# A change to a kernel

A Trainium2 kernel in Tile. Each change is traced through the code before it is run; then its result is given, and at the end why.

## The inputs

From the reference program:

~~~python
D_MODEL = 1024
BATCH = 1
SEQ = 512
DEPTH = 2
HG_HEADS = 4
HG_DIM = 128
HG_WIDTH = HG_HEADS * HG_DIM
HG_CHUNK = 64
NSA_HEADS = 8
NSA_KV_HEADS = 2
NSA_GROUP = NSA_HEADS // NSA_KV_HEADS
NSA_DIM = 64
NSA_WIDTH = NSA_HEADS * NSA_DIM
NSA_KV_WIDTH = NSA_KV_HEADS * NSA_DIM
CMP_LEN = 32
CMP_STRIDE = 16
CMP_HIDDEN = 256
SLC_LEN = 64
SLC_TOP = 16
SLC_QBLOCK = 32
WINDOW = 512
SWA_QBLOCK = 128
N_BRANCH = 3
MIX_WIDTH = HG_WIDTH + NSA_WIDTH
D_FF = ((8 * D_MODEL + 3 * 256 - 1) // (3 * 256)) * 256
ROPE_THETA = 10000.0
RMS_EPS = 1e-6
NEG = -1e30
FORCED_SCORE = 1e9
IN_SPLITS = (HG_WIDTH, HG_WIDTH, HG_WIDTH, HG_WIDTH, NSA_WIDTH,
             NSA_KV_WIDTH, NSA_KV_WIDTH, NSA_KV_WIDTH, NSA_KV_WIDTH, NSA_KV_WIDTH, NSA_KV_WIDTH,
             NSA_HEADS * N_BRANCH)
IN_WIDTH = sum(IN_SPLITS)
IN_SPLIT_POINTS = tuple(int(v) for v in np.cumsum(IN_SPLITS)[:-1])
DEPTH_2 = 1
HEAD_DIM = 64
FOX_HEADS = 8
FOX_WIDTH = FOX_HEADS * HEAD_DIM
DIFF_HEADS = 4
def setup_inputs(seed=0):
    out = dict(first_inputs(seed))
    for name, value in second_inputs(seed + 1).items():
        if name != "x":
            out[name + "_2"] = value
    return out
def setup_inputs(seed=0):
    import zlib
    import numpy as np
    out = dict(_drawn_inputs(seed))
    spreads = {}
    factors = {'hg_lb_logits': 5.621,
     'q_gain': 4.261,
     'k_gain': 4.115,
     'cmp_pe_k': 3.168,
     'g_mix_2': 3.455,
     'b_fgate_2': 4.58,
     'lambda_q2_2': 3.255,
     'lambda_k2_2': 8.0,
     'g_diff_sub_2': 7.875,
     'g_cross_2': 8.0,
     'g_mem_2': 8.0,
     'g_ffn_2': 2.915,
     'b_group_2': 8.0,
     'b_expert_2': 8.0,
     'g_final_2': 2.757}
    for name, (base, spread) in spreads.items():
        noise = np.random.default_rng([zlib.crc32(name.encode()), seed]).standard_normal(out[name].shape)
        drawn = base * np.exp(spread * noise) if base else spread * noise
        out[name] = __import__('jax').numpy.asarray(drawn.astype(out[name].dtype))
    for name, factor in factors.items():
        out[name] = (out[name] * factor).astype(out[name].dtype)
    return out
~~~

## The kernel

This version passes the check below. Parts that the changes do not touch are left out, as marked.

~~~python
import math
import numpy as np
import concourse.bass as bass
import concourse.tile as tile
from concourse import mybir
from concourse._compat import with_exitstack
F32 = mybir.dt.float32
F32R = mybir.dt.float32r
BF = mybir.dt.bfloat16
I32 = mybir.dt.int32
AF = mybir.ActivationFunctionType
OP = mybir.AluOpType
# ... lines 13 to 20 stand in the diff
D = 1024
DEPTH = 2
FF = 2816
NE = 32
CAP = 64
NEG = -1.0e30
_CONST_COLS = {}
_EARLY = ("rot", "blk64", "cmpmask", "vblk", "lmask", "cos", "sin", "sgn", "freq")
def _constants():
    cols, parts, at = _CONST_COLS, [], 0
    def add(name, a):
        nonlocal at
        a = np.asarray(a, np.float32).reshape(128, -1)
        cols[name] = (at, a.shape[1])
        at += a.shape[1]
        parts.append(a)
    p = np.arange(128)
    add("ident", np.eye(128))
# ... lines 39 to 56 left out
    for i, h in enumerate((1, 2, 4, 8, 16, 32)):
        tc_ = np.arange(64)
        t = (tc_ // h) * 2 * h + h + tc_ % h
        same = p[:, None] // (2 * h) == t[None, :] // (2 * h)
# ... lines 61 to 84 left out
    a, at = [], 0
# ... lines 86 to 101 left out
def _col(v):
    return v.reshape(-1, 128).T
def _params(x):
    cols, parts, at = _PAR_COLS, [], 0
# ... lines 106 to 111 left out
    for l in range(DEPTH):
# ... lines 113 to 118 left out
        for w in "kv":
            add(f"pe_{w}{l}", np.tile(x[f"cmp_pe_{w}"][l].T, (2, 1)))
# ... lines 121 to 126 left out
    wr = np.concatenate([x["w_group_2"][0], x["w_expert_2"][0]], 1)
    add("w_route", wr.reshape(8, 128, 36).transpose(1, 0, 2))
# ... lines 129 to 137 left out
def _layout(inp):
    x = {k: np.asarray(v) for k, v in inp.items()}
    o = {}
    o["xT"] = np.ascontiguousarray(x["x"][0].T.reshape(8, 128, T).transpose(1, 0, 2))
    o["memT"] = np.ascontiguousarray(x["mem_2"][0].T.reshape(8, 128, 256).transpose(1, 0, 2))
# ... lines 143 to 151 left out
    o["g_final"] = x["g_final_2"].reshape(1, D)
# ... lines 153 to 155 left out
    for l in range(DEPTH):
# ... lines 157 to 164 left out
        wo.append(np.concatenate([_flat(_chunks(x["w_out"][l][a:a + 512], range(0, D, 128))) for a in (0, 512)]))
        f = x["w_ffn_in"][l]
        fi.append(_chunks(f, [s for j in range(22) for s in (128 * j, FF + 128 * j)]))
        fo.append(_flat(_chunks(x["w_ffn_out"][l], range(0, D, 128))))
# ... lines 169 to 177 left out
    o["bbr"] = np.ascontiguousarray(np.stack([_flat(_chunks(x[n][0], range(0, D, 128))) for n in ("w_branch_a_2", "w_branch_b_2")]))
    o["bwo"] = np.ascontiguousarray(_chunks(x["w_out_2"][0], range(0, D, 128)))
# ... lines 180 to 183 left out
    o["co"] = np.ascontiguousarray(x["w_co_2"][0].reshape(2, 128, D))
    o["coT"] = np.ascontiguousarray(x["w_co_2"][0].T.reshape(8, 128, 256).transpose(1, 0, 2))
# ... lines 186 to 192 left out
class Net:
    def __init__(self, tc, aps):
        self.tc, self.nc, self.a = tc, tc.nc, aps
    def tile(self, shape, dt, name):
        return self.sb.tile(shape, dt, name=name, bufs=CAPS.get(name, 1))
# ... lines 198 to 202 left out
    def gate(self, t, gate):
        self.nc.gpsimd.tensor_copy(t[:CAP, :1], gate[:CAP, :1])
    def tt(self, out, a, b, op, eng=None):
        (eng or self.nc.vector).tensor_tensor(out, a, b, op=op)
    def split(self, hi, lo, src, scale=None):
        nc = self.nc
        if scale is None:
            nc.scalar.activation(hi, src, AF.Copy)
            nc.vector.tensor_tensor(lo, src, hi.bitcast(F32), op=OP.subtract)
        else:
            nc.scalar.activation(hi, src, AF.Copy, scale=scale)
            nc.vector.scalar_tensor_tensor(lo, src, scale, hi.bitcast(F32), op0=OP.mult, op1=OP.subtract)
    def wload(self, ap, width, lane=""):
        nc = self.nc
        if lane:
# ... lines 218 to 221 left out
            wh, wl = [self.tile([128, 1024], F32R, name=n) for n in ("fwh", "fwl")]
        else:
# ... lines 224 to 228 left out
            wh, wl = [x[:, j + i % 2] for j in (0, 2)]
# ... lines 230 to 239 left out
    def tmp(self):
        return self.tile([128, 512], F32, name="tmp")
    def hx(self):
        return self.mmT("lev")
    def mmT(self, name="mm"):
        return self.pp.tile([128, 512], F32, name=name, bufs=PSUM_BUFS[name])
    def c(self, name):
        at, n = _CONST_COLS[name]
        if name in _EARLY:
            at -= self.const.shape[1]
            return self.const2[:, at:at + n]
        return self.const[:, at:at + n]
    def p(self, name):
        at, n = _PAR_COLS[name]
        return self.par[:, at:at + n]
    def eps(self, i):
        at, n = _CONST_COLS["eps"]
        return self.const[:, at + i:at + i + 1]
    def wstream(self, ap, lane=""):
        n = ap.shape[0]
        for i in range(n):
            wh, wl = self.wload(ap[i], 1024, lane)
# ... lines 262 to 269 left out
    def norm(self, src, gain, n=512, pfx="x", spread=True):
# ... lines 271 to 288 left out
        if spread:
            rstd = self.rstd if n == 512 else self.tile([128, n], F32, name=pfx + "rstd")
            pb = self.mmT("X")
# ... lines 292 to 294 left out
    def sums(self, ps, sq, ones, nb, w=1, rows=slice(0, 128)):
        for b in range(nb):
            self.nc.tensor.matmul(ps[:, b * w:b * w + w], sq[rows, b * 128:b * 128 + 128], ones, start=True, stop=True)
    def rows(self, r):
# ... lines 299 to 301 left out
        nc.tensor.transpose(ps[:n, :128], r, self.c("ident"))
        t = self.tile([8, 128], F32, name="rT")[:n]
# ... lines 304 to 308 left out
    def spread_pe(self, ps, r, nb, rows=128, stride=1, at=0):
# ... lines 310 to 312 left out
            nc.vector.tensor_scalar(d[:, b * 128:b * 128 + 128], self.c("ident"), r[:, b * stride:b * stride + 1], None, op0=OP.mult)
        nc.tensor.matmul(ps[at:at + rows, :nb * 128], self.c("ones")[:, :rows], d[:, :nb * 128], start=True, stop=True)
    def spread(self, out, d, nb, at=0, stride=1):
# ... lines 316 to 322 left out
        x = self.tile([128, 8], F32, name="rsx")[:p, :n]
        y = self.tile([128, 8], I32, name="rsy")[:p, :n]
        t = self.tile([128, 8], F32, name="rst")[:p, :n]
        nc.vector.tensor_scalar(x, ms, scale, eps, op0=OP.mult, op1=OP.add)
# ... lines 327 to 334 left out
    def tokens(self, ap, ntile, kper, n, xs, rtok, nb, evac, lane=""):
        pss = [self.mmT("tok") for b in range(nb)]
        for i in range(ntile):
            wh, wl = self.wload(ap[i], kper * n, lane)
# ... lines 339 to 372 left out
        nc.scalar.activation(x, ps, AF.Copy, scale=gain)
# ... lines 374 to 379 left out
        t = self.tile([128, 8], F32, name="hr")
        self.tt(t.rearrange(v, h=2), ms.rearrange(v, h=2), rt, OP.mult)
        self.tt(t.rearrange(v, h=2), t.rearrange(v, h=2), rt, OP.mult)
        self.rsqrt(r, t, scale, eps)
        self.tt(r.rearrange(v, h=2), r.rearrange(v, h=2), rt, OP.mult)
    def nsa_k(self, ps, gain, cos, sin, rtok):
# ... lines 386 to 388 left out
        nc.scalar.activation(x, ps, AF.Copy, scale=gain)
# ... lines 390 to 392 left out
        pb = self.mmT("X")
# ... lines 394 to 396 left out
        return self.k_stack(x, into=self.tile([128, 2, 2, 512], F32R, name="KK"))
# ... lines 398 to 406 left out
        tt = self.tile([128, 2, 512], F32R, name="T")
# ... lines 408 to 421 left out
                kh, kl = [self.tile([128, n], F32R, name=m) for m in ("KH", "KL")]
# ... lines 423 to 430 left out
    def scores(self, tq, kk, qb, n, mask, extra=None):
        nc = self.nc
        S = self.mmT("S")
# ... lines 434 to 441 left out
    def p_tiles(self, widths=(128, 256, 384, 512), name="P"):
        P = self.tile([128, sum(widths)], F32, name=name)
        return [P[:, sum(widths[:i]):sum(widths[:i + 1])] for i in range(len(widths))]
    def softmax_rows(self, Ps, scores, scale=None, gate=None):
        nc = self.nc
        nb = CAPS["sb"]
        for q0 in range(0, 4, nb):
            st = self.tile([128, 4, 4], F32, name="st")[:, :, :nb]
            for i in range(nb):
                n = 128 * (q0 + i + 1)
                S = scores(q0 + i, n)
# ... lines 453 to 457 left out
                nc.scalar.activation(Ps[q0 + i], S[:, :n], AF.Exp, bias=b, scale=1.0 if scale is None else scale[q0 + i],
                                     accum_out=st[:, 1, i:i + 1])
# ... lines 460 to 464 left out
    def softmax(self, P, S, n, scale=None):
        nc = self.nc
        st = self.tile([128, 4], F32, name="st")
# ... lines 468 to 475 left out
    def transposed(self, Ps, causal=True, two=True):
        nc = self.nc
        groups = ((0,), (1,), (2, 3)) if causal else ((0,), (1,))
        res = {}
        for g in groups:
            pt = self.mmT(self.ptn)
            at, where = 0, {}
            for kc in g:
                w = 512 - 128 * kc if causal else 512
                where[kc] = (at, w)
                for qb in range(kc if causal else 0, 4):
                    o = at + (qb - (kc if causal else 0)) * 128
                    nc.tensor.transpose(pt[:, o:o + 128], Ps[qb][:, kc * 128:kc * 128 + 128], self.c("ident"))
                at += w
            if two:
                p = [self.tile([128, 512], F32R, name=m) for m in ("pth", "ptl")]
                self.split(p[0][:, :at], p[1][:, :at], pt[:, :at])
            else:
                p = [self.tile([128, 512], F32, name="pth")]
                self.nev = (self.nev + 1) % 3
                if self.nev < 1:
                    nc.vector.tensor_copy(p[0][:, :at], pt[:, :at])
                else:
                    nc.scalar.activation(p[0][:, :at], pt[:, :at], AF.Copy)
            for kc in g:
                o, w = where[kc]
                res[kc] = ([x[:, o:o + w] for x in p], 512 - w)
        return res
# ... lines 504 to 523 left out
        self.nc.vector.tensor_scalar(P, P, r, None, op0=OP.mult)
    def out_heads(self, O, row0, hi, lo):
        nc = self.nc
        r = slice(row0, row0 + 64)
        if O.shape[0] == 128:
            s, t = self.tmp(), self.tmp()
            nc.scalar.activation(t[:64], O[64:], AF.Copy)
            self.tt(s[:64], O[:64], t[:64], OP.add)
            O = s[:64]
        nc.scalar.activation(hi[r], O, AF.Copy)
        nc.vector.tensor_tensor(lo[r], O, hi[r].bitcast(F32), op=OP.subtract)
    def nsa_cv(self, l, xs, rstd, rtok):
        nc = self.nc
        n = {}
        st = self.wstream(self.a["w1"][l])
        n["stream"], n["k"], n["q"], n["pc"], n["rq"] = st, {}, {}, {}, {}
        cmp_in = []
        for i in range(2):
            ps = self.chunk(st, xs)
            xc = self.tile([128, 512], F32, name="xc")
# ... lines 544 to 554 left out
        nc.scalar.activation(gate, gl, AF.Tanh, scale=0.5)
# ... lines 556 to 568 left out
    def compress(self, l, n):
# ... lines 570 to 572 left out
        for i, s in enumerate("kv"):
            xc = n["cmp_in"][i]
# ... lines 575 to 588 left out
            for t in range(4):
                wh, wl = self.wload(self.a["c1"][l][4 * i + t], 1024)
# ... lines 591 to 599 left out
            pt = self.mmT("X")
            for kk in range(2):
                nc.tensor.transpose(pt[:, kk * 64:kk * 64 + 64], hid[:, kk * 128:kk * 128 + 128], self.c("ident")[:64, :64])
# ... lines 603 to 612 left out
        for kk in range(2):
# ... lines 614 to 626 left out
        nc.vector.tensor_scalar(dg, self.c("ident")[:64, :64], rk, None, op0=OP.mult)
# ... lines 628 to 634 left out
        self.tt(y.rearrange(v, g=2)[:, :, :31], p3[:, :64].rearrange(v, g=2)[:, :, :31], table("sin"), OP.mult)
        xv = x.rearrange(v, g=2)[:, :, :31]
        self.tt(xv, xv, table("cos"), OP.mult)
        self.tt(xv, xv, y.rearrange(v, g=2)[:, :, :31], OP.add)
# ... lines 639 to 653 left out
    def cmp_probs(self, l, n, g):
        nc = self.nc
        kh, kl = n["kc"]
        pt = self.mmT(self.ptn)
        gs = slice(g * 32, g * 32 + 32)
        for qb in range(4):
            S = self.mmT("S")
# ... lines 661 to 666 left out
            P = self.tile([128, 4, 32], F32, name="Pc")
            for h in range(4):
                nc.vector.scalar_tensor_tensor(P[:, h, :], S[:, h * 32:h * 32 + 32], n["rq"][g * 4 + h][qb], m3[:, h, :], op0=OP.mult, op1=OP.add)
            st = self.tile([128, 2, 4], F32, name="stc")
# ... lines 671 to 674 left out
            nc.vector.reciprocal(st[:, 0, :], st[:, 1, :])
# ... lines 676 to 679 left out
            self.tt(P, P, st[:, 0, :, None].to_broadcast([128, 4, 32]), OP.mult)
            nc.tensor.transpose(pt[:, qb * 128:qb * 128 + 128], P.rearrange("p a b -> p (a b)"), self.c("ident"))
        n["pc"][g] = self.tile([128, 512], F32, name="pch")
        nc.scalar.activation(n["pc"][g], pt, AF.Copy)
    def nsa_pair(self, l, n, c, hi, lo):
        nc = self.nc
        g = c // 2
        O = self.mmT("O")
        v = n["v"][0]
        heads, rows = (2 * c, 2 * c + 1), (slice(0, 64), slice(64, 128))
        for h, r in zip(heads, rows):
            nc.tensor.matmul(O[r], n["vc"][g][:, h % 4, :], n["pc"][g], start=True, stop=False)
        steps = (((0, 1), ((0, (0, 1)),)), ((2, 3), ((0, (2, 3)),)), ((), ((1, (2, 3)),)), ((), ((2, (2, 3)),)), ((), ((1, (1,)), (3, (3,)))))
        for br in range(2):
            Ps = [self.p_tiles() for h in heads]
            vs = slice(br * 128 + g * 64, br * 128 + g * 64 + 64)
            for qbs, blocks in steps:
                if qbs:
                    st = self.tile([128, 4, 4], F32, name="st")
                    for i, qb in enumerate(qbs):
                        w = 128 * (qb + 1)
                        for j, h in enumerate(heads):
                            o, scale = slice(2 * j + i, 2 * j + i + 1), n["rq"][h][qb]
                            S = self.scores(n["q"][h], n["k"][br, g], qb, w, True)
                            nc.vector.tensor_reduce(st[:, 0, o], S[:, :w], axis=AX.X, op=OP.max, negate=True)
                            self.tt(st[:, 3, o], st[:, 0, o], scale, OP.mult)
                            nc.scalar.activation(Ps[j][qb], S[:, :w], AF.Exp, bias=st[:, 3, o], scale=scale, accum_out=st[:, 1, o])
                    nc.vector.reciprocal(st[:, 2], st[:, 1])
# ... lines 708 to 710 left out
                    for i, qb in enumerate(qbs):
                        for j in range(2):
                            self.by_row(Ps[j][qb], st[:, 2, 2 * j + i:2 * j + i + 1])
                pt = self.mmT(self.ptn)
                at, where = 0, []
                for kc, qs in blocks:
                    for j in range(2):
                        where.append((kc, j, qs, at))
                        for qb in qs:
                            nc.tensor.transpose(pt[:, at:at + 128], Ps[j][qb][:, kc * 128:kc * 128 + 128], self.c("ident"))
                            at += 128
                p = self.tile([128, 512], F32, name="pth")
                nc.scalar.activation(p, pt, AF.Copy)
                for kc, j, qs, o in where:
                    w = 128 * len(qs)
                    nc.tensor.matmul(O[rows[j], qs[0] * 128:qs[0] * 128 + w], v[:, kc, vs], p[:, o:o + w],
                                     start=False, stop=br == 1 and kc == 3)
        nc.scalar.activation(hi, O, AF.Copy)
        nc.vector.tensor_tensor(lo, O, hi.bitcast(F32), op=OP.subtract)
    def hgrn_proj(self, l, xs, rstd):
        nc = self.nc
        st = self.wstream(self.a["w3"][l])
        f2, kk, qq = [[self.tile([128, 1024], F32, name=n) for i in range(2)] for n in ("lf", "kk", "qq")]
        for c in range(4):
            ps = self.chunk(st, xs)
            f = self.tmp()
            self.tt(f, ps, rstd, OP.mult)
            nc.scalar.activation(f, f, AF.Sigmoid)
            s = slice((c % 2) * 512, (c % 2) * 512 + 512)
            lf = f2[c // 2][:, s]
            nc.vector.tensor_scalar(lf, f, self.lb1[:, l, c:c + 1], self.lb0[:, l, c:c + 1], op0=OP.mult, op1=OP.add)
            nc.vector.tensor_scalar(kk[c // 2][:, s], lf, -1.0, 1.0, op0=OP.mult, op1=OP.add)
        for c in range(4):
            ps = self.chunk(st, xs)
            s = slice((c % 2) * 512, (c % 2) * 512 + 512)
            self.half_silu(qq[c // 2][:, s], ps, rstd)
        return dict(lf=f2, k=kk, q=qq, stream=st, A=[], kf=[])
    def hgrn_values(self, l, r, xs, rtok):
        v = self.tile([128, 4, 512], F32, name="v")
        def evac(b, ps):
            self.nc.scalar.activation(v[:, b, :], ps, AF.Copy, scale=rtok[:, b:b + 1])
        self.tokens(self.a["w4"][l], 4, 2, 512, xs, rtok, 4, evac)
        r["v"] = v
    def hgrn_levels(self, l, r):
        nc = self.nc
        every = slice(0, 128)
        def blocks(A, rows, off, *dims, hd=None):
            a = A[rows, hd or 0, off:off + 1]
            lead = [list(A.ap[1])] if hd is None else []
            return bass.AP(tensor=a.tensor, offset=a.offset, ap=[a.ap[0]] + lead + list(dims))
        idn = self.c("ident")
        idn = bass.AP(tensor=idn.tensor, offset=idn.offset, ap=[idn.ap[0], [0, 2], [0, 2], [1, 128]])
        for i in range(2):
            A = self.tile([128, 2, 1664], F32, name="A")
            r["A"].append(A)
            for half in range(2):
                ps = self.hx()
                for cc in range(2):
                    ch = 2 * half + cc
                    for hd in range(2):
                        s = slice(hd * 512 + ch * 128, hd * 512 + ch * 128 + 128)
                        o = (hd * 2 + cc) * 128
                        nc.tensor.matmul(ps[:, o:o + 128], r["k"][i][:, s], r["q"][i][:, s], start=True, stop=True)
                self.tt(blocks(A, every, 1024 * half, [512, 2], [1, 128]), ps.rearrange("p (a b t) -> p a b t", a=2, b=2), idn, OP.mult)
        for i in range(2):
            for x in (r["lf"][i], r["k"][i]):
# ... lines 777 to 779 left out
        for lev in range(9):
            for i in range(2):
                c, e, q, A = r["lf"][i], r["k"][i], r["q"][i], r["A"][i]
# ... lines 783 to 787 left out
                eu = self.tile([128, 512], F32, name="eu")
                nc.scalar.activation(eu.rearrange(cpt, h=h), cv[:, :, 1, :], AF.Exp)
                if lev == 0:
                    kf = self.tile([128, 1024], F32, name="kf")
                    r["kf"].append(kf)
                    nc.scalar.activation(kf, e, AF.Exp)
                else:
                    kf = r["kf"][i]
                    nc.scalar.activation(kf.rearrange(v, s=2, h=h)[:, :, 0, :], ev[:, :, 0, :], AF.Exp)
# ... lines 797 to 799 left out
                qp = eu
                self.tt(qp.rearrange(cpt, h=h), qv[:, :, 1, :], eu.rearrange(cpt, h=h), OP.mult)
                ps = self.hx()
                if h <= 64:
                    m = 64 if h == 64 else 128
                    for ch in range(4):
                        for hd in range(2):
                            o = (hd * 4 + ch) * 64
                            nc.tensor.matmul(ps[:m, o:o + 64], kf[:, hd * 512 + ch * 128:hd * 512 + ch * 128 + m],
                                             qp[:, hd * 256 + ch * 64:hd * 256 + ch * 64 + 64], start=True, stop=True)
                    if h == 64:
                        nc.vector.tensor_copy(blocks(A, slice(0, 64), 64, [512, 4], [1, 64]), ps[:64].rearrange("p (a b t) -> p a b t", a=2, b=4))
                    else:
                        mk = lm[:, lev, 0:1]
                        mk = bass.AP(tensor=mk.tensor, offset=mk.offset, ap=[mk.ap[0], [0, 4], [h, 64 // h], [1, h]])
                        for hd in range(2):
                            dst = blocks(A, every, h, [512, 4], [2 * h, 64 // h], [1, h], hd=hd)
                            nc.vector.copy_predicated(dst, mk, ps[:, hd * 256:hd * 256 + 256].rearrange("p (b n h) -> p b n h", b=4, h=h))
                elif h == 128:
                    for b in range(2):
                        for hd in range(2):
                            o = (hd * 2 + b) * 128
                            nc.tensor.matmul(ps[:, o:o + 128], kf[:, hd * 512 + b * 256:hd * 512 + b * 256 + 128],
                                             qp[:, hd * 256 + b * 128:hd * 256 + b * 128 + 128], start=True, stop=True)
                    nc.scalar.activation(blocks(A, every, 128, [1024, 2], [1, 128]), ps.rearrange("p (a b t) -> p a b t", a=2, b=2), AF.Copy)
                else:
                    for b in range(2):
                        if b:
                            ps = self.hx()
                        for hd in range(2):
                            nc.tensor.matmul(ps[:, hd * 256:hd * 256 + 256], kf[:, hd * 512 + b * 128:hd * 512 + b * 128 + 128],
                                             qp[:, hd * 256:hd * 256 + 256], start=True, stop=True)
                        a0 = 512 * b + 256 - 128 * b
                        nc.scalar.activation(A[:, :, a0:a0 + 256], ps.rearrange("p (a b) -> p a b", a=2), AF.Copy)
    def hgrn_out(self, l, r, i, xs, rstd, m):
        nc = self.nc
        A = r["A"][i]
        for hd in range(2):
            h = 2 * i + hd
            ps = self.hx()
            for sb in range(4):
                nc.tensor.matmul(ps[:, sb * 128:], r["v"][:, sb, h * 128:h * 128 + 128], A[:, hd, 512 * sb:512 + 384 * sb], start=sb == 0, stop=sb == 3)
            o, sq = self.tmp(), self.tmp()
            nc.scalar.activation(sq, ps, AF.Square)
            nc.scalar.activation(o, ps, AF.Copy, scale=self.p(f"gnorm{l}"))
            p2 = self.hx()
            self.sums(p2, sq, self.c("ones")[:, 0:1], 4)
            r4 = self.tile([128, 4], F32, name="r4")
            self.rsqrt(r4, p2[:, :4], 1.0 / 128, 1e-6)
            pb = self.hx()
            self.spread_pe(pb, r4, 4)
            self.tt(o, o, pb, OP.mult)
            pg = self.chunk(r["stream"], xs)
            z = self.tmp()
            self.half_silu(z, pg, rstd)
            self.tt(o, o, z, OP.mult)
            self.split(*m[h], o)
    def residual(self, w, xs, then=None, lane=""):
        st = self.wstream(w, lane)
        for m in range(8):
            ps = self.chunk(st, xs, out=self.mmT(lane + "mm"))
            self.tt(self.h[:, m, :], self.h[:, m, :], ps, OP.add)
            if then:
                then(m)
    def layer1(self, l):
        nc = self.nc
        xs, rstd, rtok = self.norm(self.h, self.p(f"norm_mix{l}"))
        mt = [self.tile([128, 2, 2, 512], F32R, name=f"m{i}") for i in range(8 // 2)]
        m = [[mt[k // 2][:, k % 2, i] for i in range(2)] for k in range(8)]
        self.fgate, self.ngate = rtok, 0
# ... lines 870 to 877 stand in the diff
            self.cmp_probs(l, v["n"], g)
        def H(h):
# ... lines 880 to 885 stand in the diff
            v["r"] = self.hgrn_proj(l, xs, rstd)
        def L(i):
            self.hgrn_levels(l, v["r"])
        def A(i):
            self.hgrn_values(l, v["r"], xs, rtok)
        def O(i):
            self.hgrn_out(l, v["r"], i, xs, rstd, m)
        def R(i):
            self.residual(self.a["wo"][l][4 * i:4 * i + 4], m[4 * i:4 * i + 4], lane=("f", "")[i])
        F = dict(K=K, Q=Q, C=C, H=H, V=V, W=W, P=P, L=L, A=A, O=O, R=R)
        steps = ORDER.split()
        for step in steps:
            F[step[0]](int(step[1]))
        xs, rstd, rtok = self.norm(self.h, self.p(f"norm_ffn{l}"))
        hid = []
        st = self.wstream(self.a["fi"][l])
        for j in range(22):
            pg = self.chunk(st, xs)
            pu = self.chunk(st, xs)
            g = self.tmp()
            u = self.tmp()
# ... lines 907 to 913 left out
    def rope_tables(self):
# ... lines 915 to 919 left out
        a, k, r = self.tmp(), self.tmp(), self.tmp()
# ... lines 921 to 935 left out
        nc.scalar.activation(self.c("sin")[:, :512], a, AF.Sin, scale=self.c("sgn"))
        nc.scalar.activation(self.c("cos")[:, :512], r, AF.Sin)
    def forget_rows(self, xs, rstd):
        nc = self.nc
        wh = self.tile([128, 64], F32R, name="wfh")
        wl = self.tile([128, 64], F32R, name="wfl")
        self.after(wh, rstd)
        self.after(wl, rstd)
        self.split(wh, wl, self.p("w_flog"))
        ps = self.mmT("X")
        for k in range(8):
            s = slice(8 * k, 8 * k + 8)
            self.mm3(ps[:8], (wh[:, s], wl[:, s]), xs[k], k == 0, k == 7)
        x, e, u, w = [self.tmp()[:8] for _ in range(4)]
# ... lines 950 to 953 left out
        nc.scalar.activation(e, e, AF.Exp)
        nc.vector.tensor_scalar(u, e, 1.0, None, op0=OP.add)
        nc.vector.scalar_tensor_tensor(e, u, 1.0, e, op0=OP.subtract, op1=OP.subtract)
        nc.scalar.activation(u, u, AF.Ln)
        nc.scalar.activation(w, u, AF.Exp, scale=-1.0)
        self.tt(e, e, w, OP.mult)
        nc.vector.tensor_scalar(x, x, 0.0, None, op0=OP.min)
        self.tt(x, x, u, OP.subtract)
        self.tt(x, x, e, OP.add)
        one = self.tmp()[:8]
        nc.vector.tensor_scalar(one, rstd[:8], 0.0, 1.0, op0=OP.mult, op1=OP.add)
        nc.vector.tensor_tensor_scan(u, one, x, 0.0, op0=OP.mult, op1=OP.add)
        cc = self.tile([128, 512], F32R, name="cc")
        nc.vector.tensor_scalar(cc[:64], rstd[:64], 0.0, None, op0=OP.mult)
        nc.scalar.activation(cc[:8], u, AF.Copy, scale=-1.0)
        nc.vector.scalar_tensor_tensor(cc[32:40], u, -1.0, cc[:8].bitcast(F32), op0=OP.mult, op1=OP.subtract)
        return cc
    def fox(self, xs, rstd, rtok, ya):
# ... lines 972 to 976 left out
        for j in range(2):
            sel0 = self.tmp()
            self.after(sel0, rtok)
            nc.sync.dma_start(sel0, ms[:, j * 512:j * 512 + 512])
            nc.scalar.activation(selt.rearrange("p a b -> p (a b)")[:, j * 512:j * 512 + 512], sel0, AF.Copy)
        def evac(b, ps):
            self.values_in(v, b, ps, rtok[:, b:b + 1])
        st = self.wstream(self.a["bfqk"])
        for c in range(4):
# ... lines 986 to 990 left out
            for s in range(2):
                h = 2 * c + s
                O = self.mmT("O")
                Ps = self.p_tiles()
                self.softmax_rows(Ps, lambda qb, w: self.scores(q[s], k[s], qb, w, True, (selt[:40, h, :], cc[:40])))
                pts = self.transposed(Ps)
                for kc in range(4):
                    p, q0 = pts[kc]
                    vk = v[0][:, kc, h]
                    self.pv(O[:, q0:], vk, p, kc == 0, kc == 3)
                self.out_heads(O, s * 64, *ya[c])
    def diff(self, xs, rstd, rtok, yb):
# ... lines 1003 to 1005 left out
        for j in range(2):
# ... lines 1007 to 1009 left out
            nc.vector.tensor_reduce(lam[:, j:j + 1], pr, axis=AX.X, op=OP.add)
        nc.scalar.activation(lam[:, 2:4], lam[:, 0:2], AF.Exp)
        self.tt(lam[:, 4:5], lam[:, 3:4], lam[:, 2:3], OP.subtract)
# ... lines 1013 to 1015 left out
        r8 = self.column(4)
        nc.vector.tensor_scalar(r8, rtok, 0.125, None, op0=OP.mult)
# ... lines 1018 to 1020 left out
        st = self.wstream(self.a["bdqk"])
        for h in range(4):
            x = self.tmp()
            nc.scalar.activation(x, self.chunk(st, xs), AF.Copy)
# ... lines 1025 to 1028 left out
            Ps, P2s = self.p_tiles(), self.p_tiles(name="P2")
            for qb in range(4):
                w = 128 * (qb + 1)
                P1, P2 = Ps[qb], P2s[qb]
                r1 = self.softmax(P1, self.scores(q[0], k[0], qb, w, True), w, r8[:, qb:qb + 1])
                r2 = self.softmax(P2, self.scores(q[1], k[1], qb, w, True), w, r8[:, qb:qb + 1])
                self.tt(r2, r2, lam[:, 5:6], OP.mult)
                self.by_row(P2, r2)
                nc.vector.scalar_tensor_tensor(P1, P1, r1, P2, op0=OP.mult, op1=OP.add)
            pts = self.transposed(Ps, two=False)
            O = self.mmT("O")
            for kc in range(4):
                p, q0 = pts[kc]
                vs = slice(h * 128, h * 128 + 128)
                self.pv(O[:, q0:], v[0][:, kc, vs], p, kc == 0, kc == 3)
            o, sq = self.tmp(), self.tmp()
            nc.scalar.activation(sq, O, AF.Square)
            nc.scalar.activation(o, O, AF.Copy, scale=lam[:, 6:7])
            p2 = self.mmT("X")
            self.sums(p2, sq, self.c("ones")[:, 0:1], 4)
            r4 = self.tile([128, 4], F32, name="r4")
            self.rsqrt(r4, p2[:, :4], 1.0 / 128, 1e-5)
            pb = self.tmp()
            self.spread(pb, self.rows(r4), 4)
            self.tt(o, o, pb, OP.mult)
# ... lines 1054 to 1056 left out
        st = self.wstream(self.a["bga"][i], lane)
# ... lines 1058 to 1063 left out
    def branch(self, i, ys, ts, out, lane=""):
        st = self.wstream(self.a["bbr"][i], lane)
        for m, t in enumerate(ts):
            out(m, t, self.chunk(st, ys, out=self.mmT(lane + "mm")))
    def mix2(self):
        nc = self.nc
        self.ptn = "PU"
# ... lines 1071 to 1078 left out
        self.fgate, self.ngate = rtok, 0
# ... lines 1080 to 1088 left out
        def then(m):
            if m == CAPS["m0"]:
                nc.gpsimd.tensor_copy(self.first, self.h[:, m, :1])
        self.residual(self.a["bwo"], mg, then)
    def memory(self, gate):
# ... lines 1094 to 1102 left out
        wr = self.p("w_route").rearrange("p (k n) -> p k n", k=8)
        pr = self.mmT("X")
        for c in range(2):
            for k in range(8):
                nc.tensor.matmul(pr[:, c * 36:c * 36 + 36], coT[:, k, c * 128:c * 128 + 128], wr[:, k, :], start=k == 0, stop=k == 7)
        self.cr = [self.tile([128, 72], F32R, name=n) for n in ("crh", "crl")]
        self.split(*self.cr, pr[:, :72])
        st = self.wstream(self.a["ck"])
        mem = self.tile([128, 8, 256], F32R, name="mem")
        mv = self.tile([128, 2, 256], F32, name="memv")
        mk = mem[:, :8].rearrange("p (h a) n -> p h a n", h=4)
        self.mk = []
        for c in range(2):
            x = self.scaled(self.chunk(st, ms, n=256)[:, :256], mrstd, n=256)
            self.mk += self.k_stack(x, 256, mk[:, 2 * c:2 * c + 2])
        def evac(b, ps):
            nc.scalar.activation(mv[:, b, :], ps[:, :256], AF.Copy, scale=mtok[:, b:b + 1])
        self.tokens(self.a["cv"], 2, 4, 256, ms, mtok, 2, evac)
        self.mv = mv
    def cross(self):
        nc = self.nc
        v = self.mv
        xs, rstd, rtok = self.norm(self.h, self.p("g_cross"), spread=False)
# ... lines 1126 to 1134 stand in the diff
        r8 = self.column(4)
# ... lines 1136 to 1164 stand in the diff
        nc = self.nc
        self.x_d = self.tc.dram_tile([T, D], F32, name="x_d")
        wr = self.p("w_route").rearrange("p (k n) -> p k n", k=8)
# ... lines 1168 to 1174 stand in the diff
            for i, s in enumerate(halves):
                pt = self.mmT(self.ptn)
                for j in range(4):
                    nc.tensor.transpose(pt[:, j * 128:j * 128 + 128], self.h[:, 4 * i + j, tok[b]], self.c("ident"))
                if i:
# ... lines 1180 to 1189 stand in the diff
        outs = [(b, i) for b in range(4) for i in range(2)]
        for g in (outs[:4], outs[4:]):
            pss = [self.mmT("lev") for _ in g]
            for c, (wh, wl) in enumerate(ws):
                for ps, (b, i) in zip(pss, g):
                    self.mm3(ps, [x[:, tok[b]] for x in o[c]], (wh[:, halves[i]], wl[:, halves[i]]), c == 0, c == 1)
            for ps, (b, i) in zip(pss, g):
                x = xt[b][:, halves[i]]
                self.tt(x, x, ps, OP.add)
                nc.scalar.activation(self.tmp(), x, AF.Square, accum_out=sq[:, 4 * i + b:4 * i + b + 1])
                if i:
                    nc.sync.dma_start(self.x_d[tok[b], :], xt[b])
        for b in range(4):
            for c in range(2):
                n = slice(c * 36, c * 36 + 36)
                self.mm3(new[b], [x[:, tok[b]] for x in o[c]], (ph[:, n], pL[:, n]), c == 0, c == 1)
        self.tt(self.lg, self.lg, pn[:, :144], OP.add)
        self.ms = self.column(4)
        self.tt(self.ms, sq[:, :4], sq[:, 4:], OP.add)
    def moe(self, out):
        nc, tc = self.nc, self.tc
        list_d = tc.dram_tile([T * NE, 3], I32, name="list_d")
        y_d = tc.dram_tile([2 * T, D], F32, name="y_d")
# ... lines 1213 to 1215 left out
        at = {}
# ... lines 1217 to 1236 left out
        sel, pos, tmp, ohs = part(once, 4, 32), part(once, 4, 32), part(once, 8, 32), part(once, 8, 32)
        rank, row, rowm = part(once, 8), part(once, 2, 4), part(once, 2, 4)
# ... lines 1239 to 1247 left out
        self.rsqrt(rt, self.ms, 1.0 / D, 1e-6)
        pl = self.lg
# ... lines 1250 to 1253 left out
        def onehot(oh, v, m, down, n):
            self.tt(oh, v, bc(m, n), OP.is_equal)
            self.tt(oh, oh, self.c(down)[:, None, :].to_broadcast([128, 4, n]), OP.mult)
            nc.vector.tensor_reduce(col(10), oh, axis=AX.X, op=OP.max)
# ... lines 1258 to 1261 left out
        nc.vector.tensor_reduce(col(0), gl, axis=AX.X, op=OP.max)
# ... lines 1263 to 1267 left out
        nc.vector.tensor_reduce(col(2), sel, axis=AX.X, op=OP.max)
        onehot(oh1, sel, col(2), "down32", 32)
        nc.vector.scalar_tensor_tensor(sel.rearrange(fb), oh1.rearrange(fb), -3.0e30, sel.rearrange(fb), op0=OP.mult, op1=OP.add)
        nc.vector.tensor_reduce(col(3), sel, axis=AX.X, op=OP.max)
        onehot(oh2, sel, col(3), "down32", 32)
        self.tt(M, oh1, oh2, OP.add)
        pp = self.mmT("X")
# ... lines 1275 to 1280 left out
        two = [128, 2, 4, 32]
        def pick(v, out):
            self.tt(tmp.rearrange("p (j b) n -> p j b n", j=2), ohs.rearrange("p (j b) n -> p j b n", j=2), v, OP.mult)
            nc.vector.tensor_reduce(out, tmp, axis=AX.X, op=OP.add)
# ... lines 1285 to 1287 left out
        pick(pos[:, None].to_broadcast(two), rank)
        self.tt(hot, self.c("iota64")[:, None, :].to_broadcast([128, 8, 64]), bc(rank, 64), OP.is_equal)
        self.tt(ent[:, :, :32], bc(rowm.rearrange("p a b -> p (a b)"), 32), ohs, OP.mult)
        for i in range(2):
            if i == 1:
                self.tt(ent[:, :, 32:].rearrange("p (j b) n -> p j b n", j=2), ohs.rearrange("p (j b) n -> p j b n", j=2),
                        rt[:, None, :, None].to_broadcast(two), OP.mult)
            pli = self.mmT("X")
            for b in range(8):
                nc.tensor.matmul(pli[:CAP, :32], hot[:, b, :], ent[:, b, 32 * i:32 * i + 32], start=b == 0, stop=b == 7)
            if i == 1:
                nc.vector.tensor_copy(rtp[:CAP], pli[:CAP, :32])
            else:
                nc.vector.tensor_scalar(li[:CAP, 1], pli[:CAP, :32], 2048.0, None, op0=OP.add)
                nc.vector.tensor_scalar(li[:CAP, 0], li[:CAP, 1], 1, None, op0=OP.arith_shift_right)
        nc.vector.tensor_copy(cnt, pc[:, :32])
        self.tt(ge, gl, bc(col(0), 4), OP.subtract, nc.gpsimd)
        nc.scalar.activation(ge, ge, AF.Exp)
        nc.vector.tensor_reduce(col(1), ge, axis=AX.X, op=OP.add)
        self.tt(col(4), col(3), col(2), OP.subtract, nc.gpsimd)
        nc.scalar.activation(col(4), col(4), AF.Exp)
        nc.gpsimd.tensor_scalar(col(5), col(4), 1.0, None, op0=OP.add)
        self.tt(col(5), col(5), col(1), OP.mult, nc.gpsimd)
        nc.vector.reciprocal(col(6), col(5))
        self.tt(col(7), col(6), col(4), OP.mult, nc.gpsimd)
        place, entry = part(keep, 8, dt=I32), part(keep, 2, 4, 3, dt=I32)
        def places():
            exp = part(once, 8)
            nc.gpsimd.tensor_copy(exp[:CAP, :1], last[0][:, :1])
            pick(self.c("iota32")[:, None, None, :].to_broadcast(two), exp)
# ... lines 1318 to 1321 left out
        def full_list():
            big = self.tmp()[:, :T * NE * 3 // 128].bitcast(I32)
            nc.gpsimd.memset(big, 1 << 20)
            nc.gpsimd.dma_start(list_d.rearrange("(p a) o -> p (a o)", p=128), big)
            for b in range(4):
                for j in range(2):
                    nc.gpsimd.indirect_dma_start(
                        out=list_d[:, :], out_offset=bass.IndirectOffsetOnAxis(ap=place[:, 4 * j + b:4 * j + b + 1], axis=0),
# ... lines 1330 to 1332 left out
        nc.vector.tensor_copy(ready[:CAP], li[:CAP, 0, :1])
        ring, nring = [], CAPS["ring"]
# ... lines 1335 to 1351 left out
        def gather(xg, li_e):
            nc.gpsimd.indirect_dma_start(
                out=xg, out_offset=None, in_=self.x_d[:, :],
                in_offset=bass.IndirectOffsetOnAxis(ap=li_e[0], axis=0), bounds_check=T - 1, oob_is_err=False)
        one, two_ = slice(0, CAP), slice(CAP, 2 * CAP)
        def front(xg, li_e, wgu, pool="mm"):
            nc.scalar.activation(xg[:CAP], xg[:CAP], AF.Copy, scale=li_e[2])
            pt = self.mmT(self.ptn)
            for k in range(8):
                nc.tensor.transpose(pt[:, k * 64:k * 64 + 64], xg[:CAP, k * 128:k * 128 + 128], self.c("ident")[:CAP, :CAP])
            x = self.tile([128, 8, CAP], F32, name="ex")
            self.tt(x, pt.rearrange("p (k n) -> p k n", k=8), self.p("g_ffn")[:, :, None].to_broadcast([128, 8, CAP]), OP.mult)
            ps = self.mmT(pool)
            for t in range(4):
                w = weights(wgu[t])
                for kk in range(2):
                    k = 2 * t + kk
                    for i, r in enumerate((one, two_)):
                        at = 1024 * i + 512 * kk
# ... lines 1371 to 1373 left out
            h = self.tile([CAP, 512], F32, name="eh")
            self.tt(h, ps[two_], sg[two_], OP.mult)
            return h
        def back(h, li_e, wd):
            f3 = "p a b -> p (a b)"
            pt = self.mmT(self.ptn)
            for k in range(4):
                nc.tensor.transpose(pt[:, k * 64:k * 64 + 64], h[:, k * 128:k * 128 + 128], self.c("ident")[:CAP, :CAP])
            hT = self.tile([128, 4, CAP], F32, name="ehT")
            nc.vector.tensor_copy(hT.rearrange(f3), pt[:, :256])
# ... lines 1384 to 1419 left out
            nc.gpsimd.tensor_scalar(dg[:, i * 128:i * 128 + 128], self.c("ident"), s4[:, i // 2, 6 + i % 2:7 + i % 2], None, op0=OP.mult)
        idn = self.tile([128, 128], F32, name="idn")
        self.gate(idn, y)
        nc.gpsimd.tensor_copy(idn, self.c("ident"))
# ... lines 1424 to 1428 left out
        nc.vector.tensor_reduce(cmax, cnt, axis=AX.X, op=OP.max)
# ... lines 1430 to 1446 left out
        nl = CAPS["nl"]
        lo, hi = slice(0, nl), slice(nl, D)
# ... lines 1449 to 1470 left out
def tile_net(ctx, tc, aps, out):
    nc = tc.nc
    N = Net(tc, aps)
    N.ptn = "PT"
    N.sb = ctx.enter_context(tc.tile_pool(name="sb"))
    N.pp = ctx.enter_context(tc.tile_pool(name="pp", space=PSUM))
# ... lines 1477 to 1501 left out
    nc.gpsimd.tensor_copy(N.identb, N.c("ident"))
    mk = N.tile([128, 128], F32, name="mk")
# ... lines 1504 to 1506 left out
    wr = N.p("w_route").rearrange("p (k n) -> p k n", k=8)
# ... lines 1508 to 1510 left out
    lg = N.p("lb").rearrange("p (l c) -> p l c", l=2)
# ... lines 1512 to 1545 left out
~~~

## The check

Each version is built for the chip and then run in the instruction-level simulator with its race detector on. The run must end, and the outputs must be finite and agree with the reference within bounds. A version can fail by a data race, a semaphore race, a deadlock, NaN or inf, wrong values, a read of memory that it has not written, or a refusal by the build. The simulator fills memory that was never written with NaN and refuses most reads of bytes that still belong to an earlier tile. Tile gives a tile its slot at its first write; tiles of one tag take their slots in the order in which the code first writes them, while other ready work may be reordered; a deadlock over slots is found when the kernel is built. The race detector takes semaphore waits and drains, with what follows from them, as order. Queue order serves between TensorE's matmuls and transposes, except in the row-tile case below; on another engine it does not order a compute instruction's write after an earlier compute instruction's read, whatever the distance. It also counts as data races, when nothing orders them, two engines on one PSUM bank and 32-partition quadrant, reads included; two matmuls from different row tiles of one tiling mode into one bank and quadrant; and two Pool instructions in which different Q7 cores both read or both write the same 16 partitions, the cores being counted from each operand's start partition. A wait on an engine's compute instruction covers its earlier compute instructions. Most reads of SBUF or PSUM bytes last written under another tensor's name are refused, padding included.

## Change 1, to the kernel above

~~~diff
--- before.py
+++ after.py
@@ -13,8 +13,8 @@
 AX = mybir.AxisListType
 PSUM = bass.MemoryType.PSUM
 PSUM_BUFS = dict(mm=3, fmm=2, tok=4, lev=4, S=3, PT=2, PU=2, O=1, X=2)
-CAPS = dict(rT=2, m0=6, sb=1, nl=512, g0=4, w=3, wh=2, wl=2, tmp=5, lf=2, kk=2, KK=2, qq=2, A=2, eu=3, kf=2, xc=1, rq=4, KH=4, KL=4, T=4, Pc=2,
-            P=4, P2=2, pth=2, ptl=3, st=8, stc=2, r4=2, rsx=3, rsy=3, rst=3, hr=2, xtok=2, mh=8, ml=8,
+CAPS = dict(rT=2, m0=6, sb=1, nl=512, g0=5, w=3, wh=2, wl=2, tmp=5, lf=2, kk=2, KK=2, qq=2, A=2, eu=3, kf=2, xc=2, rq=4, KH=4, KL=4, T=4, Pc=2,
+            P=4, P2=2, pth=3, ptl=3, st=8, stc=2, r4=2, rsx=3, rsy=3, rst=3, hr=2, xtok=2, mh=8, ml=8,
             hh=22, hl=22, gt=10, sq=2, fw=1, fwh=2, fwl=2, yh=8, yl=8, mgh=8, mgl=8, MKH=4, MKL=4, yt=4, xt=4, ring=20, xgs=2, esg=2, eh=2, ex=2, ehT=2, ey=2, fs=4, fo=4)
 ORDER = "P0 L0 A0 V0 O0 O1 W0 K0 Q0 Q1 C0 H0 H1 K1 Q2 Q3 C1 H2 H3 R0 R1"
 T = 512
@@ -870,8 +870,6 @@
         v = dict()
         def K(g):
             self.nsa_k_chunk(l, v["n"], xs, rtok, g)
-            if not g:
-                self.fgate = v["n"]["k"][0, 0][0].bitcast(F32)
         def Q(c):
             self.nsa_q_chunk(l, v["n"], xs, rtok, c)
         def C(g):
@@ -880,6 +878,7 @@
             self.nsa_pair(l, v["n"], h, *m[4 + h])
         def V(i):
             v["n"] = self.nsa_cv(l, xs, rstd, rtok)
+            self.fgate = v["n"]["v"][0][:, 3]
         def W(i):
             self.compress(l, v["n"])
         def P(i):
@@ -1126,9 +1125,7 @@
         self.early = rtok
         self.xgs = []
         for i in range(CAPS["xgs"]):
-            if i == 0:
-                both = self.tile([128, 2, D], F32, name="xg")
-            t = both[:CAP, i]
+            t = self.tile([CAP, D], F32, name=f"xg{i}")
             nc.gpsimd.tensor_copy(t.rearrange("p (a b) -> p a b", a=2), self.h[:CAP, 6:8, :])
             self.xgs.append(t)
         st = self.wstream(self.a["cq"])
@@ -1136,29 +1133,44 @@
         nc.vector.tensor_scalar(r8, rtok, 0.125, None, op0=OP.mult)
         o = [[self.tile([128, 512], F32R, name=n) for n in ("yh", "yl")] for k in range(2)]
         qs = [q for c in range(2) for q in self.q_stack(self.chunk(st, xs))]
-        for h in range(4):
-            O = self.mmT("O")[:64]
-            P = self.tile([128, 4, 256], F32, name="P2")
+        rows = (slice(0, 64), slice(64, 128))
+        for c in range(2):
+            O = self.mmT("O")
+            P = [self.tile([128, 4, 256], F32, name="P2") for a in range(2)]
             for j in range(2):
-                S = self.mmT("S")
-                for i in range(2):
-                    q = qs[h][:, (2 * j + i) * 128:(2 * j + i) * 128 + 128]
-                    nc.tensor.matmul(S[:, i * 256:i * 256 + 256], q, self.mk[h][0][:, :256], start=True, stop=False)
-                    nc.tensor.matmul(S[:, i * 256:i * 256 + 256], q, self.mk[h][1][:, :256], start=False, stop=True)
-                m = self.tile([128, 2, 4], F32, name="st")
-                nc.vector.tensor_reduce(m[:, :, 0], S.rearrange("p (a b) -> p a b", a=2), axis=AX.X, op=OP.max, negate=True)
-                self.tt(m[:, :, 1], m[:, :, 0], r8[:, 2 * j:2 * j + 2], OP.mult)
-                for i in range(2):
-                    nc.scalar.activation(P[:, 2 * j + i, :], S[:, i * 256:i * 256 + 256], AF.Exp, bias=m[:, i, 1:2],
-                                         scale=r8[:, 2 * j + i:2 * j + i + 1], accum_out=m[:, i, 2:3])
-                nc.vector.reciprocal(m[:, :, 3], m[:, :, 2])
-                for i in range(2):
-                    nc.vector.tensor_scalar(P[:, 2 * j + i, :], P[:, 2 * j + i, :], m[:, i, 3:4], None, op0=OP.mult)
-            pts = self.transposed([P[:, i, :] for i in range(4)], causal=False, two=False)
-            for kc in range(2):
-                vs = slice(h * 64, h * 64 + 64)
-                nc.tensor.matmul(O, v[:, kc, vs], pts[kc][0][0], start=kc == 0, stop=kc == 1)
-            self.out_heads(O, (h % 2) * 64, *o[h // 2])
+                for a in range(2):
+                    h = 2 * c + a
+                    S = self.mmT("S")
+                    for i in range(2):
+                        q = qs[h][:, (2 * j + i) * 128:(2 * j + i) * 128 + 128]
+                        nc.tensor.matmul(S[:, i * 256:i * 256 + 256], q, self.mk[h][0][:, :256], start=True, stop=False)
+                        nc.tensor.matmul(S[:, i * 256:i * 256 + 256], q, self.mk[h][1][:, :256], start=False, stop=True)
+                    m = self.tile([128, 2, 4], F32, name="st")
+                    nc.vector.tensor_reduce(m[:, :, 0], S.rearrange("p (a b) -> p a b", a=2), axis=AX.X, op=OP.max, negate=True)
+                    self.tt(m[:, :, 1], m[:, :, 0], r8[:, 2 * j:2 * j + 2], OP.mult)
+                    for i in range(2):
+                        nc.scalar.activation(P[a][:, 2 * j + i, :], S[:, i * 256:i * 256 + 256], AF.Exp, bias=m[:, i, 1:2],
+                                             scale=r8[:, 2 * j + i:2 * j + i + 1], accum_out=m[:, i, 2:3])
+                    nc.vector.reciprocal(m[:, :, 3], m[:, :, 2])
+                    for i in range(2):
+                        nc.vector.tensor_scalar(P[a][:, 2 * j + i, :], P[a][:, 2 * j + i, :], m[:, i, 3:4], None, op0=OP.mult)
+                for kc in range(2):
+                    pt = self.mmT(self.ptn)
+                    for a in range(2):
+                        for i in range(2):
+                            at = a * 256 + i * 128
+                            nc.tensor.transpose(pt[:, at:at + 128], P[a][:, 2 * j + i, kc * 128:kc * 128 + 128], self.c("ident"))
+                    p = self.tile([128, 512], F32, name="pth")
+                    if kc:
+                        nc.vector.tensor_copy(p, pt)
+                    else:
+                        nc.scalar.activation(p, pt, AF.Copy)
+                    for a in range(2):
+                        vs = slice((2 * c + a) * 64, (2 * c + a) * 64 + 64)
+                        nc.tensor.matmul(O[rows[a], j * 256:j * 256 + 256], v[:, kc, vs], p[:, a * 256:a * 256 + 256], start=kc == 0, stop=kc == 1)
+            hi, lo = o[c]
+            nc.scalar.activation(hi, O, AF.Copy)
+            nc.vector.tensor_tensor(lo, O, hi.bitcast(F32), op=OP.subtract)
         self.late = o[1][0].bitcast(F32)
         self.by_tokens(o)
     def by_tokens(self, o):
@@ -1168,7 +1180,7 @@
         xt = [self.tile([128, D], F32, name="xt") for b in range(4)]
         halves = [slice(0, 512), slice(512, D)]
         po, pn = self.mmT("tok"), self.mmT("tok")
-        old, new = [[p[:, b * 36:b * 36 + 36] for b in range(4)] for p in (po, pn)]
+        new = [pn[:, b * 36:b * 36 + 36] for b in range(4)]
         self.lg = self.tile([128, 144], F32, name="logits")
         tok = [slice(b * 128, b * 128 + 128) for b in range(4)]
         for b in range(4):
@@ -1180,10 +1192,19 @@
                     nc.vector.tensor_copy(xt[b][:, s], pt)
                 else:
                     nc.scalar.activation(xt[b][:, s], pt, AF.Copy)
-        for b in range(4):
-            for k in range(8):
-                nc.tensor.matmul(old[b], self.h[:, k, tok[b]], wr[:, k, :], start=k == 0, stop=k == 7)
-        nc.vector.tensor_copy(self.lg, po[:, :144])
+        side = (slice(0, 36), slice(64, 100))
+        for k in range(8):
+            nc.tensor.matmul(po[side[k % 2]], wr[:, k, :], self.h[:, k, :], start=k < 2, stop=k >= 6)
+        lt = self.tmp()
+        pt = self.mmT(self.ptn)
+        for r in side:
+            nc.scalar.activation(lt[r], po[r], AF.Copy)
+        for i, r in enumerate(side):
+            for b in range(4):
+                at = i * 144 + b * 36
+                nc.tensor.transpose(pt[:, at:at + 36], lt[r, tok[b]], self.c("ident")[r, r])
+        nc.vector.tensor_copy(self.lg, pt[:, :144])
+        self.tt(self.lg, self.lg, pt[:, 144:288], OP.add)
         ws = [self.wload(self.a["co"][c], 1024) for c in range(2)]
         sq = self.column(8)
         ph, pL = self.cr
~~~

### Trace

1. The diff, hunk by hunk.
- CAPS: `g0` 4→5, `xc` 1→2, `pth` 2→3, `ptl` 2→3 (SBUF tags).
- `K`/`V`: `self.fgate` moves from the k tile in `K(0)` to `v["n"]["v"][0][:, 3]` in `V`.
- `cross`, gather buffers: one `xg` tile [128, 2, D] becomes `xg0`, `xg1`, each [CAP, D].
- `cross`, attention: heads in pairs; `O` is one full PSUM tile with rows 0:64 and 64:128; tags `S`, `P2`, `st`, `self.ptn`, `pth`; `out_heads` replaced by one copy and one subtract.
- `by_tokens`: `old` dropped; `po` now holds transposed logits in partitions 0:36 and 64:100.
- `by_tokens`: `lt` from `tmp`, eight transposes into one `self.ptn` tile, then a copy and an add into `self.lg`.

2. CAPS. `xc`, `pth` and `ptl` each add one 2 KiB slot per partition. `xg` was 2 × 4096 B in one tile and is now two tiles of 4096 B: equal. The SBUF total cannot be formed from the printed lines. The use of `g0` is in lines left out.

3. `fgate`. ORDER runs `P0 L0 A0 V0`, so `V` sets the gate after `nsa_cv` returns, earlier than `K0` did. `nsa_pair` reads `v[:, kc, vs]` for kc 0..3, so index 3 exists, and it multiplies with an F32 `p`, which fits dropping the bitcast. The readers of `fgate` in the f lane and the writer of `v` are left out.

4. `xg{i}`. `CAPS.get(name, 1)` gives one slot each. The copy writes [64, 2, 512] from `self.h[:CAP, 6:8, :]`, both starting at partition 0, so the same Q7 cores serve both sides. Every byte is written under the new name before `moe` reads it.

5. Slots in the attention loop. `P2` has 2 slots and each c takes two tiles. For c=0 they are first written in the order P[0] (j=0, a=0), P[1] (j=0, a=1). Can c=1 deadlock on them? It needs the c=0 tiles released; their last readers are the j=1 transposes of c=0, which wait on nothing from c=1. `O` has 1 slot: the c=1 tile is first written at j=0, kc=0 and waits for `hi`/`lo` of c=0, which come earlier in the code. `S` (3), `PU` (2), `pth` (3) and `st` (8) are each consumed within a trip. No cycle forms.

6. Indices. c=0, j=0, kc=0: `pt` columns 0, 128, 256, 384 receive P[0][0], P[0][1], P[1][0], P[1][1], keys 0:128. All 512 columns are written, so the full copy into `p` reads nothing stale. `p[:, a*256:a*256+256]` holds queries 0:256 of head a, sent to `O[rows[a], 0:256]`. Last trip c=1, j=1, kc=1, a=1: h=3, `vs` = 192:256, P[1][2..3], keys 128:256, output `O[64:128, 256:512]`. That matches the old layout, row0 = (h % 2) × 64 in `o[h // 2]`.

7. Accumulation in `O`. Two heads and two column halves share one bank: does a `start=True` break an open group? The Trainium skill, PSUM — Partial Sum Buffer, states that a first matmul clears the written-bits, not the data, over the whole bank for the quadrants it writes. Head a=0 writes quadrants 0–1 and a=1 quadrants 2–3, so their groups are independent. In each pair of quadrants the order is j=0 kc=0 (start), j=0 kc=1 (stop), j=1 kc=0 (start), j=1 kc=1. The j=1 start clears bits of columns 0:256 only after that group is finished, and the data stays. Both matmuls take K=128 operands from partition 0, so they are the same row tile and differ by column tile. After four trips all of `O` is written. ScalarE then VectorE read `O`, ordered by `hi`.

8. Router logits. `wr[:, k, :]` is [128, 36] as the stationary operand, `self.h[:, k, :]` is [128, 512], and the output is 36 partitions × 512 columns, one bank. Even k go to partitions 0:36 (quadrants 0–1), odd k to 64:100 (quadrants 2–3). k=0 and k=1 start, k=6 and k=7 stop. Start partitions 0 and 64 are legal column positions, and the two groups share no quadrant. The sum of both sides is the full sum over k, transposed.

9. `lt`. `nc.scalar.activation(lt[r], po[r], AF.Copy)` writes rows 0:36 and 64:100 only, and the transposes read `lt[r, tok[b]]`, the same rows. `self.c("ident")[64:100, 64:100]` is a 36 × 36 identity starting at partition 64, matching `lt[64:100]`. Columns: i=0 gives at = 0, 36, 72, 108, up to 144; i=1 gives 144, 180, 216, 252, up to 288. The reads `pt[:, :144]` and `pt[:, 144:288]` cover exactly these. The add has one PSUM input, which is allowed.

10. The transposes and their row tiles. For i=0 both operands start at partition 0 with K=36; for i=1 both start at partition 64 with K=36. The Trainium skill, TensorE: Matmul & The Clock Gate, states that a transpose is a matmul and that the row position of the tile comes from where the operands start in SBUF. So i=0 runs in the row tile at 0 and i=1 in the row tile at 64, with equal shapes and hence one tiling mode. All eight write `pt`, a single [128, 512] F32 tile, one bank, on all 128 partitions, so all four quadrants.

11. Is the pair (i=0, b=3) and (i=1, b=0) ordered? They are neighbours on TensorE and write disjoint columns, 108:144 and 144:180. The i=1 transposes wait for the ScalarE copy of `lt[64:100]`, which depends on the k=7 matmul into `po`, not on any i=0 transpose. The copy `nc.vector.tensor_copy(self.lg, pt[:, :144])` stands after both loops in the code; the i=1 writes precede it in program order, so they do not wait for it. Tile gives two TensorE instructions queue order only. The check accepts queue order between TensorE instructions except across row tiles, and it counts two matmuls from different row tiles of one tiling mode into one bank and quadrant as a data race. No printed line puts a wait or drain between the two groups. The race follows on every schedule.

12. Weighing. Slots (step 5), indices (6), accumulation (7, 8) and written bytes (4, 9) close. SBUF growth is about 6 KiB against an unknown total, and the uses of `g0` and `fgate` are unseen; a refusal there would come first but nothing printed shows one. The certain fault is step 11: the transposes from partitions 0 and 64 into the one bank of `pt` in `by_tokens`. The forecast is a build that succeeds and a run stopped by that PSUM data race.

Verdict before the run: it fails with a data race (chance of passing: 7 in 100).

### Result

The version failed with a data race.

~~~text
PsumBankConflict: PSUM bank conflict (core 0): PE WRITE(PU_15090) and the earlier PE WRITE(PU_15090) both use PSUM bank 7, partitions 0-31, and nothing orders them: the earlier instruction is PE instruction #8922 and engine PE is only synchronized with PE instructions through #8902. PSUM collision: two Tensor Engine matmuls from different row tiles (stationary operands at SBUF partitions 0 and 64, tiling mode 64x128) write the same PSUM bank quadrant (partitions 0-127 and 0-127) without ordering. The PE array runs different row tiles of one tiling mode concurrently; on trn2 this is NRT error 1004 (PSUM_COLLISION) at 4 or more fp32 columns per matmul and silently wrong sums at 1-2 columns.
Prior Instruction I-15096 :  PE Matmult out=[dt.float32@PU_15090_set+108:[[512, 128], [1, 36]]] in=[dt.float32@const_61_set:[[9442, 36], [1, 36]], dt.float32@tmp_15089_set+384:[[512, 36], [1, 128]]] start_tensor_calc=True stop_tensor_calc=True is_transpose=True tile_size=(64, 128) tile_position=(0, 0) 
Current Instruction I-15097 :  PE Matmult out=[dt.float32@PU_15090_set+144:[[512, 128], [1, 36]]] in=[dt.float32@const_61_set+604352:[[9442, 36], [1, 36]], dt.float32@tmp_15089_set+32768:[[512, 36], [1, 128]]] start_tensor_calc=True stop_tensor_calc=True is_transpose=True tile_size=(64, 128) tile_position=(64, 0) 
~~~

## Trying a fix

Steps 10 and 11 found this fault. `I-15096` is the transpose i=0, b=3 at `PU_15090_set+108`, position (0, 0); `I-15097` is i=1, b=0 at +144, position (64, 0). Both write bank 7, and PE is synchronized only through #8902, before #8922. Each row tile needs its own PSUM tile.

~~~diff
--- before.py
+++ after.py
@@ -1197,13 +1197,13 @@
             nc.tensor.matmul(po[side[k % 2]], wr[:, k, :], self.h[:, k, :], start=k < 2, stop=k >= 6)
         lt = self.tmp()
-        pt = self.mmT(self.ptn)
+        pts = [self.mmT(self.ptn) for _ in side]
         for r in side:
             nc.scalar.activation(lt[r], po[r], AF.Copy)
         for i, r in enumerate(side):
             for b in range(4):
-                at = i * 144 + b * 36
-                nc.tensor.transpose(pt[:, at:at + 36], lt[r, tok[b]], self.c("ident")[r, r])
-        nc.vector.tensor_copy(self.lg, pt[:, :144])
-        self.tt(self.lg, self.lg, pt[:, 144:288], OP.add)
+                at = b * 36
+                nc.tensor.transpose(pts[i][:, at:at + 36], lt[r, tok[b]], self.c("ident")[r, r])
+        nc.vector.tensor_copy(self.lg, pts[0][:, :144])
+        self.tt(self.lg, self.lg, pts[1][:, :144], OP.add)
         ws = [self.wload(self.a["co"][c], 1024) for c in range(2)]
         sq = self.column(8)
~~~

Each row tile now writes its own bank, and two live tiles never share one. `PU` has 2 slots: the pair takes both, waits only for earlier evacuations, and is released by the copy and the add before any later `PU` tile. Columns 0:144 of each are written and read. SBUF is unchanged. The remaining risk is a second fault in `moe`, behind the stopped run, from the split `xg` tiles. Chance of passing: 80 in 100.

The patched version passed the check.

The run confirms that one `self.ptn` tile per row tile removes the conflict, and that the fault feared in `moe` does not show in the check; the patched version was not run on a chip. The patch cures the fault and adds no wait between the two groups of transposes. A second PSUM tile is one cure rather than a need: one tile would also do if a wait ordered the i=1 transposes after the i=0 ones. It gives up a spare slot: both `PU` slots are held until the copy and the add. No other printed place shows the slip.

## Why change 1 failed

The deciding rule is in the message and in the Trainium skill, PSUM — Partial Sum Buffer: different row tiles may not use one bank at the same time, and software must order them. Before the change, the router matmuls took all 128 rows of `self.h[:, k, tok[b]]` and `wr[:, k, :]`, so they ran in one row tile, where queue order serves.

The fault would also matter on a chip: that skill page reports error 1004 at four or more fp32 columns per matmul, and these write 36 (not run on a chip).

The trace in hindsight. The forecast was right, and steps 10 and 11 decided it. Step 1's label of `g0` as an SBUF tag has no printed line behind it. Steps 2 and 3 rested on left-out lines (the use of `g0`, the readers of `fgate`, the SBUF total). The run reached `by_tokens`, so the build accepted the space and the slots. The patched version differs only in the PSUM tiles of the transposes, their columns and the two reads, so in the simulator the `fgate` move, the paired accumulation in `O` (step 7) and the two groups in `po` (step 8) hold.

To carry over. When a change adds matmuls or PE transposes whose operands start at different SBUF partitions, such as 0 and 64, check whether they write the same PSUM bank and quadrant with no wait or drain that orders them. Disjoint columns and queue order on TensorE do not separate different row tiles of one tiling mode.
